# A change to a kernel

A Trainium2 kernel in raw Bass. Each change is traced through the code before it is run; then its result is given, and at the end why.

## The inputs

From the reference program:

~~~python
D_MODEL = 1024
BATCH = 1
SEQ = 512
DEPTH = 2
GRID_W = 64
CTX_LEN = 256
HEAD_DIM = 64
ROPE_THETA = 10000.0
EPS = 1e-6
Q_BLOCK = 128
NEG = -1e30
A_HEADS = 4
A_DQK = 64
A_DV = 2 * A_DQK
B_HEADS = 8
B_KV_HEADS = 2
B_DH = 64
WINDOW = 128
C_HEADS = 8
C_Q_RANK = 256
C_KV_RANK = 128
C_NOPE = 64
C_ROPE = 32
C_DV = 64
D_HEADS = 4
D_DK = 64
D_DV = 128
D_GATE_RANK = 16
D_GATE_TAU = 16.0
D_CHUNK = 64
P_HEADS = 8
P_NKEYS = 128
P_EXPERTS = P_NKEYS * P_NKEYS
P_DKEY = 256
P_TOPK = 16
P_TOK_BLOCK = 128
EVEN_SIZES = (A_HEADS * 2 * A_DQK, A_HEADS * 2 * A_DQK, A_HEADS * A_DV,
              B_HEADS * B_DH, B_KV_HEADS * B_DH, B_KV_HEADS * B_DH)
ODD_SIZES = (C_Q_RANK, C_KV_RANK, C_ROPE,
             D_HEADS * D_DK, D_HEADS * D_DK, D_HEADS * D_DV, D_GATE_RANK, D_GATE_RANK, D_HEADS * D_DV)
EVEN_IN = sum(EVEN_SIZES)
ODD_IN = sum(ODD_SIZES)
kernel_name = "hybrid_diffusion_diffattn_swa_mla_gla_peer"
F32 = jnp.float32
~~~

The reference program's inputs, by name, type and shape:

~~~text
x: float32 [1, 512, 1024]
c: float32 [1, 1024]
ctx: float32 [1, 256, 1024]
c_ctx: float32 [1024]
w_mod: float32 [2, 1024, 6144]
b_mod: float32 [2, 6144]
norm1: float32 [2, 1024]
norm2: float32 [2, 1024]
e_w_in: float32 [1, 1024, 2304]
e_w_out: float32 [1, 1024, 1024]
a_qn: float32 [1, 64]
a_kn: float32 [1, 64]
a_lq1: float32 [1, 64]
a_lk1: float32 [1, 64]
a_lq2: float32 [1, 64]
a_lk2: float32 [1, 64]
a_gn: float32 [1, 128]
b_qn: float32 [1, 64]
b_kn: float32 [1, 64]
b_sink: float32 [1, 8]
o_w_in: float32 [1, 1024, 1984]
o_w_out: float32 [1, 1024, 1024]
c_gq: float32 [1, 256]
c_gkv: float32 [1, 128]
c_wq_up: float32 [1, 256, 768]
c_wkv_up: float32 [1, 128, 1024]
c_qn: float32 [1, 96]
c_kn: float32 [1, 96]
d_wg_f: float32 [1, 16, 256]
d_bg_f: float32 [1, 256]
d_wg_b: float32 [1, 16, 256]
d_bg_b: float32 [1, 256]
d_gn: float32 [1, 128]
p_wq: float32 [2, 1024, 2048]
p_keys: float32 [2, 8, 2, 128, 128]
p_u: float32 [2, 16384, 1024]
p_v: float32 [2, 16384, 1024]
~~~

## The kernel

This version passes the check below. Parts that the changes do not touch are left out, as marked.

~~~python
from contextlib import ExitStack, contextmanager
import numpy as np
import concourse.bass as bass
from concourse import mybir
P = 128
D = 1024
KC = D // P
CTX, SEQ = 256, 512
CT, XT = CTX // P, SEQ // P
NT = CT + XT
TOK = NT * P
BANK = 512
# ... lines 13 to 22 left out
C_HEADS, C_NOPE, C_ROPE, C_DV = 8, 64, 32, 64
# ... lines 24 to 48 left out
class Stage:
# ... lines 50 to 58 left out
    def sb(self, name, shape, dt=F32):
        return self.ctx.enter_context(self.nc.sbuf_tensor(f"{self.name}_{name}", shape, dt))
# ... lines 61 to 63 left out
    def pool_dma_sems(self, m, name, n):
        return [m.ctx.enter_context(self.nc.semaphore(f"{self.name}_{name}{i}")) for i in range(n)]
# ... lines 66 to 70 left out
    def put(self, slot, item):
        self.items.setdefault(slot, []).append(item)
# ... lines 73 to 128 left out
def start(nc, m, a):
    with Stage(nc, "mod") as s:
# ... lines 131 to 137 left out
        with nc.Block() as block:
# ... lines 139 to 144 left out
            def _(act):
# ... lines 146 to 154 left out
                act.dma_start(m.ident[:, :], a["ident"]).then_inc(streams_loaded, 16)
# ... lines 156 to 203 left out
def modulated_norm(nc, m, name, vec, tiles, h_of, prefetch=None, keep=None):
    with Stage(nc, name) as s:
# ... lines 206 to 208 left out
        turned, copied, scaled, kept = s.sem("turned"), s.sem("copied"), s.sem("scaled"), s.sem("kept")
        with nc.Block() as block:
# ... lines 211 to 248 left out
            def _(pe):
                for n, t in enumerate(tiles):
# ... lines 251 to 253 left out
                    for k in range(KC):
                        tr = pe.transpose(m.ps[:, 2 * (n % 2) + k // 4, (k % 4) * P:(k % 4 + 1) * P],
                                          h_of(t)[:, k * P:(k + 1) * P], m.ident[:, :])
                    tr.then_inc(turned, 1)
# ... lines 258 to 349 left out
class InWeights:
# ... lines 351 to 355 left out
    def load(self, sp, n):
        for half in range(2):
            c = 2 * self.ORDER[n] + half
            if c < EVEN_IN // 256:
                sp.dma_start(self.w[:, n % 2, half].rearrange("p k n -> p (k n)"), self.src[c]).then_inc(self.loaded[n % 2], 16)
# ... lines 361 to 387 left out
        scaled, near_ready, rotated, copied = s.sem("scaled"), s.sem("near_ready"), s.sem("rotated"), s.sem("copied")
# ... lines 389 to 509 left out
class Turns:
    def __init__(self, m, s, bank):
        self.m, self.bank = m, bank
# ... lines 513 to 516 left out
        self.turned, self.copied = s.sem("part_turned"), s.sems("part_copied", 2)
        self.rest_turned, self.rest_copied = s.sem("rest_turned"), s.sem("rest_copied")
        self.at = {"turn": Table(), "copy": Table()}
        for n in range(len(self.rest)):
            self.at["turn"].put(3 + 6 * n, n)
            self.at["copy"].put(5 + 6 * n, n)
    def turn(self, pe, part, bank):
        x, blocks = part
        for j in range(blocks):
            tr = pe.transpose(self.m.ps[:, bank, j * P:(j + 1) * P], x[:, j * P:(j + 1) * P], self.m.ident[:, :])
        return tr
    def begin_tensor(self, pe):
        for n, part in enumerate(self.first):
            self.turn(pe, part, n).then_inc(self.turned, 1)
# ... lines 531 to 537 left out
    def tensor(self, pe, slot):
        for n in self.at["turn"](slot):
            if n:
                pe.wait_ge(self.rest_copied, n)
            self.turn(pe, self.rest[n], self.bank).then_inc(self.rest_turned, 1)
# ... lines 543 to 547 left out
class HeadUnits:
    def __init__(self, m, s, units, begin, probs, probsT, width, s_bank, s_banks, t_bank, o_bank):
        self.m, self.units, self.probs, self.probsT = m, units, probs, probsT
# ... lines 551 to 553 left out
        self.turned, self.copied, self.valued, self.taken = (s.sem(x) for x in ("turned", "copied", "valued", "taken"))
        self.width, self.split, self.splits = width, s.sem("split"), 0
        self.S = m.ps[:, s_bank:s_bank + s_banks, :].rearrange("p b n -> p (b n)").rearrange("p (c n) -> p c n", c=2)
        self.T, self.O = m.ps[:, t_bank, :], m.ps[:, o_bank, 0:P]
        names = ("score", "find", "exp", "mix", "turn", "copy", "value", "take")
# ... lines 559 to 561 left out
        for n, (t, i) in enumerate(units):
            b, a_head = begin[n], i < A_HEADS
            parts = [(0 if a_head else c, j) for c in range(1 if a_head else 2) for j in range(len(self.blocks(n)))]
            assert n == 0 or b + 4 > last_turn
            self.at["score"].put(b, n)
            self.at["find"].put(b + 3, n)
            self.at["exp"].put(b + 4, n)
# ... lines 569 to 574 left out
            for first in range(0, len(parts), 4):
                r = len(self.rounds)
                self.rounds.append((n, parts[first:first + 4]))
                for name, d in (("turn", 0), ("copy", 2), ("value", 2)):
# ... lines 579 to 581 left out
            self.at["take"].put(at + 2, n)
# ... lines 583 to 602 left out
        both = banks[0] & banks[1]
# ... lines 604 to 606 left out
    def tensor(self, pe, slot):
        m, KV = self.m, self.m.KV
        for r in self.at["value"](slot):
# ... lines 610 to 612 left out
            if n and r == self.first_round[n]:
                pe.wait_ge(self.taken, n)
            for x, (c, j) in enumerate(parts):
                vals = slice(VA + i * P, VA + (i + 1) * P) if i < A_HEADS else slice(VB + c * B_DH, VB + (c + 1) * B_DH)
                cols = slice(0, A_DV) if i < A_HEADS else slice(c * B_DH, (c + 1) * B_DH)
                mm = pe.matmul(self.O[:, cols], self.probsT[:, r % 2, x * P:(x + 1) * P], KV[:, self.blocks(n)[j], vals],
                               start=(j == 0), stop=(j == last), skip_group_check=True)
            mm.then_inc(self.valued, 1)
        for r in self.at["turn"](slot):
# ... lines 622 to 628 left out
            for x, (c, j) in enumerate(parts):
                tr = pe.transpose(self.T[:, x * P:(x + 1) * P], self.probs[:, c, j * P:(j + 1) * P], m.ident[:, :])
            tr.then_inc(self.turned, 1)
        for n in self.at["score"](slot):
# ... lines 633 to 646 left out
    def vector(self, dve, slot):
        m = self.m
        for n in self.at["take"](slot):
# ... lines 650 to 664 left out
            o.then_inc(self.taken, 1)
        for n in self.at["mix"](slot):
            w = len(self.blocks(n)) * P
            p0, p1 = self.probs[:, 0, 0:w], self.probs[:, 1, 0:w]
# ... lines 669 to 676 left out
        for n in self.at["find"](slot):
# ... lines 678 to 695 left out
    def scalar(self, act, slot):
        m = self.m
        for r in self.at["copy"](slot):
# ... lines 699 to 702 left out
            act.copy(self.probsT[:, r % 2, 0:wide], self.T[:, 0:wide]).then_inc(self.copied, 1)
        for n in self.at["exp"](slot):
# ... lines 705 to 709 left out
            if n >= 2:
                act.wait_ge(self.taken, n - 1)
            for c in range(2):
                e = act.activation(self.probs[:, c, 0:w], self.S[:, c, 0:w], ACT.Exp, bias=self.bias[:, n % 2, c:c + 1],
# ... lines 714 to 719 left out
def context_attention(nc, m, a):
    with Stage(nc, "ca") as s, Stage(nc, "ca0") as s0, Stage(nc, "ca1") as s1:
        mods, turns = Modulation(m, a, s, 1, [0, 1, 2], 8, (0,)), Turns(m, s, 1)
        heads = []
        for t, st in enumerate((s0, s1)):
            heads.append(HeadUnits(m, st, [(t, i) for i in range(2 * A_HEADS)], [12 * n + 6 * t for n in range(2 * A_HEADS)],
                                   st.sb("probs", [P, 2, CT * P]), st.sb("probsT", [P, 2, BANK]), CT * P, 2 + t, 1, 4 + 2 * t, 5 + 2 * t))
# ... lines 727 to 764 left out
def latents(nc, m, a, soft, silu):
    QW, KVW, GW, HN = C_HEADS * C_DQ, C_HEADS * (C_NOPE + C_DV), 2 * G_HEADS * G_DK, C_HEADS
    with Stage(nc, "lt") as s:
# ... lines 768 to 794 left out
        with nc.Block() as block:
            @block.sync
            def _(sp):
                half = GW // 2
# ... lines 799 to 804 left out
                sp.dma_start(gate_bias[:, 0:half], rows(a["d_bg_f"])).then_inc(loaded, 16)
                sp.dma_start(gate_bias[:, half:GW], rows(a["d_bg_b"])).then_inc(loaded, 16)
                sp.wait_ge(cleared, 1)
                sp.dma_start(wg[0:G_RANK, 0:half], a["d_wg_f"][0]).then_inc(loaded, 16)
                sp.dma_start(wg[G_RANK:2 * G_RANK, half:GW], a["d_wg_b"][0]).then_inc(loaded, 16)
            @block.tensor
            def _(pe):
                def turn(t):
# ... lines 813 to 816 left out
                    for n, (c, w) in enumerate(cols):
                        tr = pe.transpose(m.ps[0:w, 0, n * P:(n + 1) * P], m.Z[:, t, c:c + w], m.ident[:, :])
                    tr.then_inc(turned, 1)
# ... lines 820 to 838 left out
                turn(0)
                pe.wait_ge(loaded, 96)
                for t in range(NT):
                    if t + 1 < NT:
                        turn(t + 1)
                    up(t)
            @block.scalar
            def _(act):
# ... lines 847 to 856 left out
                def square(t):
# ... lines 858 to 861 left out
                    act.copy(m.V[:, t, :].rearrange("p (h d) -> p h d", h=HN),
                             kv_heads(t)[:, :, C_NOPE:C_NOPE + C_DV])
# ... lines 864 to 980 left out
class SoonUnits:
    PITCH = 14
    def __init__(self, m, s, first, s_bank, t_bank, o_bank):
        self.m = m
        self.probs = s.sb("probs", [P, 2, NT * P])
        self.top, self.bias, self.den, self.rec = (s.sb(x, [P, 2]) for x in ("top", "bias", "den", "rec"))
        (self.turned, self.copied, self.scored, self.biased, self.exped, self.normed, self.valued, self.taken) = (
            s.sem(x) for x in ("turned", "copied", "scored", "biased", "exped", "normed", "valued", "taken"))
        self.kq = [m.H[0:C_DQ, 2 + r, 0:BANK] for r in range(2)]
        self.probsT = [m.H[:, r, 0:BANK] for r in range(2)]
        self.oT = m.hT[:, 0:4, :]
        self.S = m.ps[:, s_bank:s_bank + 2, :].rearrange("p b n -> p (b n)")[:, 0:NT * P]
        self.T, self.o_bank = m.ps[:, t_bank, :], o_bank
        self.at = {name: Table() for name in ("prepare", "k_copy", "score", "find", "exp", "norm", "turn", "copy", "value", "take")}
        put = lambda name, slot, item: self.at[name].put(slot, item)
        for h in range(C_HEADS):
            b = first + self.PITCH * h
            ready = 0 if h == 0 else b - self.PITCH + 7
            for r in range(2):
                put("prepare", ready + r, (h, r))
                put("k_copy", ready + r + 1, (h, r))
            for x in range(2):
                for name, d in (("score", 0), ("find", 1), ("exp", 3), ("norm", 4)):
                    put(name, b + 4 * x + d, 2 * h + x)
            for i, d in enumerate((5, 9, 11)):
                put("turn", b + d, (h, i))
                put("copy", b + d + 1, (h, i))
                put("value", b + d + 2, (h, i))
            put("take", b + 14, h)
# ... lines 1010 to 1016 left out
    def half(self, h):
        return slice((h % 2) * C_DV, (h % 2 + 1) * C_DV)
    def tensor(self, pe, slot):
        m, K = self.m, C_DQ
        for u in self.at["score"](slot):
# ... lines 1022 to 1029 left out
        for h, r in self.at["prepare"](slot):
# ... lines 1031 to 1033 left out
            for n in range(4):
                tr = pe.transpose(self.T[0:K, n * P:(n + 1) * P], src[4 * r + n], m.ident[:, :])
            tr.then_inc(self.turned, 1)
        for h, i in self.at["turn"](slot):
            pe.wait_ge(self.normed, 2 * h + (1 if i == 0 else 2))
            pe.wait_ge(self.copied, self.turned_at(h, i))
            for n, (x, j) in enumerate(self.blocks(i)):
                tr = pe.transpose(self.T[:, n * P:(n + 1) * P], self.probs[:, x, j * P:(j + 1) * P], m.ident[:, :])
            tr.then_inc(self.turned, 1)
        for h, i in self.at["value"](slot):
            pe.wait_ge(self.copied, self.turned_at(h, i) + 1)
            if h and i == 0:
                pe.wait_ge(self.taken, h)
            for n, (x, j) in enumerate(self.blocks(i)):
                mm = pe.matmul(m.ps[self.half(h), self.o_bank, x * P:(x + 1) * P], m.V[:, j, h * C_DV:(h + 1) * C_DV],
                               self.probsT[(3 * h + i) % 2][:, n * P:(n + 1) * P],
                               start=(j == 0), stop=(j == NT - 1), skip_group_check=True)
            mm.then_inc(self.valued, 1)
    def vector(self, dve, slot):
        m = self.m
        for u in self.at["find"](slot):
# ... lines 1055 to 1059 left out
        for u in self.at["norm"](slot):
# ... lines 1061 to 1064 left out
            dve.tensor_scalar(self.probs[:, u % 2, :], self.probs[:, u % 2, :], self.rec[:, c], None, ALU.mult).then_inc(self.normed, 1)
        for h in self.at["take"](slot):
            dve.wait_ge(self.valued, 3 * h + 3)
            dve.tensor_copy(self.oT[self.half(h), h // 2, :], m.ps[self.half(h), self.o_bank, 0:2 * P]).then_inc(self.taken, 1)
    def scalar(self, act, slot):
        for u in self.at["exp"](slot):
# ... lines 1071 to 1074 left out
            act.activation(self.probs[:, u % 2, :], self.S, ACT.Exp, bias=self.bias[:, c], scale=C_DQ ** -0.5,
                           accum_out=self.den[:, c]).then_inc(self.exped, 1)
        for h, r in self.at["k_copy"](slot):
# ... lines 1078 to 1080 left out
            act.copy(self.kq[r], self.T[0:C_DQ, :]).then_inc(self.copied, 1)
        for h, i in self.at["copy"](slot):
# ... lines 1083 to 1085 left out
            act.copy(self.probsT[(3 * h + i) % 2], self.T).then_inc(self.copied, 1)
class LinearUnits:
# ... lines 1088 to 1090 left out
    def __init__(self, m, a, s, bank, soft, silu):
# ... lines 1092 to 1100 left out
        self.bank = bank
# ... lines 1102 to 1106 left out
        self.at = {name: Table() for name in ("gate", "silu", "sums", "exps", "scale", "turn", "copy", "kv", "update", "product",
                                              "mask", "output", "out_take", "root", "finish")}
        put = lambda name, slot, item: self.at[name].put(slot, item)
        put("gate", self.GATE, 0)
        b = self.SUMS
        for t in range(NT):
# ... lines 1113 to 1115 left out
            if t >= CT:
                put("turn", b + 8, t - CT)
# ... lines 1118 to 1145 left out
    def tensor(self, pe, slot):
        m, KW = self.m, self.KW
        A, B, C, _ = self.banks()
# ... lines 1149 to 1163 left out
        for x in self.at["turn"](slot):
            pe.wait_ge(self.scaled, CT + x + 1)
            for n in range(4):
                d, c = n // 2, n % 2 * P
                pe.transpose(A[:, n * P:(n + 1) * P], self.up[:, d, c:c + P], m.ident[:, :])
                tr = pe.transpose(B[:, n * P:(n + 1) * P], self.down[:, d, c:c + P], m.ident[:, :])
            tr.then_inc(self.turned, 1)
# ... lines 1171 to 1215 left out
    def vector(self, dve, slot):
# ... lines 1217 to 1263 left out
        for _ in self.at["finish"](slot):
# ... lines 1265 to 1267 left out
            for x in range(XT):
                for h in range(G_HEADS):
                    c = slice(C_HEADS * C_DV + h * G_DV, C_HEADS * C_DV + (h + 1) * G_DV)
                    dve.scalar_tensor_tensor(out=m.H[:, x, c], in0=m.H[:, x, c], scalar=self.ss[:, x, h:h + 1],
                                             in1=m.Z[:, CT + x, DR + h * G_DV:DR + (h + 1) * G_DV], op0=ALU.mult, op1=ALU.mult)
    def scalar(self, act, slot):
        m = self.m
        A, B, C, _ = self.banks()
        both = lambda x: x.rearrange("p (d n) -> p d n", d=2)
# ... lines 1277 to 1293 left out
        for x in self.at["out_take"](slot):
# ... lines 1295 to 1299 left out
            act.copy(m.H[:, x, C_HEADS * C_DV:D].rearrange("p (a b v) -> p b a v", b=2, v=G_DV),
# ... lines 1301 to 1347 left out
def expert_numbers(dve, m, layer, t, best, pos, at_, iota, hot, posf, part, partf, num, shift, total, shifted, chosen, exped):
# ... lines 1349 to 1359 left out
    for half in range(2):
        dve.tensor_tensor(hot, iota.unsqueeze(1).broadcast_to([P, SLOTS, TOPK]),
                          partf[:, half, :].unsqueeze(2).broadcast_to([P, SLOTS, TOPK]), ALU.is_equal)
        dve.drain()
        dve.tensor_tensor(h4, h4, halves[:, :, half, :].unsqueeze(2).broadcast_to([P, PH, TOPK, TOPK]), ALU.mult)
        dve.drain()
        dve.tensor_reduce(num[:, half, :], hot, AX.X, ALU.add)
# ... lines 1367 to 1383 left out
def first_choice(nc, m, a, layer, tiles, stream, w_out, first, src_of, h_of, grouped=False):
# ... lines 1385 to 1390 left out
    with Stage(nc, f"fc{layer}") as s:
# ... lines 1392 to 1409 left out
        q_done, qT_ready, scored, taken, claimed = (s.sem(x) for x in ("q_done", "qT_ready", "scored", "taken", "claimed"))
# ... lines 1411 to 1416 left out
        with nc.Block() as block:
# ... lines 1418 to 1442 left out
            def _(pe):
                def turn(n):
                    if grouped:
                        pe.wait_ge(o_ready, n + 1)
                    for k in range(first, KC):
                        tr = pe.transpose(m.ps[:, 2 * n + k // 4, (k % 4) * P:(k % 4 + 1) * P],
                                          src_of(tiles[n])[:, k * P:(k + 1) * P], m.ident[:, :])
                    tr.then_inc(o_turned, 1)
# ... lines 1451 to 1463 left out
                def hturn(n):
                    pe.wait_ge(h_ready, n + 1)
                    for k in range(KC):
                        tr = pe.transpose(m.ps[:, 2 * n + k // 4, (k % 4) * P:(k % 4 + 1) * P],
                                          h_of(tiles[n])[:, k * P:(k + 1) * P], m.ident[:, :])
                    tr.then_inc(h_turned, 1)
# ... lines 1470 to 1479 left out
                def score(u):
# ... lines 1481 to 1483 left out
                    else:
                        pe.wait_ge(taken, u - 1)
                    pe.matmul(m.ps[:, 6 + u % 2, 0:P], qT[:, u % 2, :], w_q[u % RING][:, KC * P:(KC + 1) * P],
                              start=True, stop=True).then_inc(scored, 1)
                for n in range(2):
                    turn(n)
# ... lines 1490 to 1492 left out
                for u in range(NU):
                    query(u)
                    if u:
                        score(u - 1)
                    if u == HTURN:
                        hturn(1)
                score(NU - 1)
            @block.scalar
            def _(act):
# ... lines 1502 to 1515 left out
                def score(u):
                    act.wait_ge(scored, u + 1)
                    dst = sc if u < NH else later
                    act.copy(dst[:, u % NH, :], m.ps[:, 6 + u % 2, 0:P]).then_inc(taken, 1)
# ... lines 1520 to 1530 left out
                for u in range(NU):
                    query(u)
                    if u:
                        score(u - 1)
# ... lines 1535 to 1539 left out
                score(NU - 1)
            @block.vector
            def _(dve):
# ... lines 1543 to 1548 left out
                def norm(n):
# ... lines 1550 to 1577 left out
                norm(0)
                gated(1, 0, BANK, 3)
                gated(1, BANK, D, 4)
                norm(1)
                for h in range(0, NH, 4):
                    dve.wait_ge(taken, h + 4)
# ... lines 1584 to 1597 left out
class LateScores:
    NH = 2 * PH
    def __init__(self, m, a, s, layer, groups, outs, out_slots, begin, pace, turned_of, q_banks, score_banks, place=None):
# ... lines 1601 to 1614 left out
        self.at = {name: Table() for name in ("load", "query", "query_copy", "score", "score_copy", "store")}
        self.copied = {}
        self.buffer = []
        last_use = []
        for g in range(len(groups)):
            for c in range(outs):
                self.add_item(out_slots[g][c], last_use)
            for hh in range(NH):
                u, slot = g * NH + hh, begin[g] + int(pace[g] * hh)
# ... lines 1624 to 1630 left out
                self.at["score"].put(scored, u)
# ... lines 1632 to 1661 left out
    def begin(self, sp):
# ... lines 1663 to 1675 left out
    def tensor(self, pe, slot):
        m = self.m
        nq, ns = len(self.q_banks), len(self.score_banks)
        for u in self.at["score"](slot):
# ... lines 1680 to 1728 left out
class LatentMixer:
    LOAD = 5
    def __init__(self, m, a, s, place, groups, begin, post, pace):
# ... lines 1732 to 1745 left out
        self.heads = HeadUnits(m, s, units, begin, s.sb("probs", [P, 2, NT * P]), s.sb("probsT", [P, 2, BANK]), NT * P, 2, 3, 5, 6)
        put = lambda name, slot, item: self.at[name].put(slot, item)
# ... lines 1748 to 1785 left out
    def begin(self, sp):
        m = self.m
        sp.dma_start(self.shift[:, :], rows(m.mods[0, 0:1, 3 * D:4 * D])).then_inc(self.vec_loaded, 16)
        self.late.begin(sp)
# ... lines 1790 to 1802 left out
    def tensor(self, pe, slot):
        m = self.m
        for g, i, r in self.at["o_turn"](slot):
# ... lines 1806 to 1810 left out
            for k in range(4):
                c = (4 * r + k) * P
                tr = pe.transpose(m.ps[:, 7, k * P:(k + 1) * P], m.R[:, t, c:c + P], m.ident[:, :])
            tr.then_inc(self.o_turned, 1)
# ... lines 1815 to 1828 left out
        for g, i, r in self.at["h_turn"](slot):
# ... lines 1830 to 1833 left out
            for k in range(4):
                c = (4 * r + k) * P
                tr = pe.transpose(m.ps[:, 7, k * P:(k + 1) * P], self.h_of(t)[:, c:c + P], m.ident[:, :])
            tr.then_inc(self.h_turned, 1)
# ... lines 1838 to 1877 left out
    def scalar(self, act, slot):
        m = self.m
        junk = self.hT[:, :, :].rearrange("p k c -> p (k c)")
        for g, i in self.at["gn_root"](slot):
            act.wait_ge(self.heads.taken, 8 * self.first[g + 1])
# ... lines 1883 to 1902 left out
class NextFront:
    CHUNKS, COLS = 8, ODD_IN // 8
    NORM_AT, FIRST, UNIT = (440, 453, 474, 520), 548, 6.5
    VEC_AT = (434, 465)
    def __init__(self, m, a, mixer, added, tiles, s):
# ... lines 1908 to 1913 left out
        probs = mixer.heads.probs[:, :, :].rearrange("p c n -> p (c n)")
        probsT = mixer.heads.probsT[:, :, :].rearrange("p c n -> p (c n)")
        self.h = probs[:, 0:D]
        self.staged = [x[:, 0:n * cols].rearrange("p (x c) -> p x c", c=cols) for x in (probs, probsT)]
# ... lines 1918 to 1924 left out
        self.at = {name: Table() for name in ("vec", "square", "scale", "norm", "shift", "turn", "turned", "load", "unit",
                                              "take", "store")}
        for v, slot in enumerate(self.VEC_AT):
            self.at["vec"].put(slot, v)
        for x, slot in enumerate(self.NORM_AT):
            if x % 2 == 0:
                self.at["scale"].put(slot, x // 2)
            for d, name in ((0, "square"), (3, "norm"), (4, "shift"), (5, "turn"), (7, "turned")):
                self.at[name].put(slot + d, x)
        for c in range(self.CHUNKS):
            for x in range(n):
                j = c * n + x
                slot = self.FIRST + int(self.UNIT * j)
                for part in range(2):
                    self.at["unit"].put(slot + part, (c, x, part))
                self.at["take"].put(slot + 3, (c, x))
# ... lines 1941 to 1948 left out
    def sync(self, sp, slot):
        m = self.m
        for v in self.at["vec"](slot):
            st = 1 - v
            if v == 0:
                sp.wait_ge(self.mixer.heads.taken, len(self.mixer.heads.units))
# ... lines 1955 to 1973 left out
    def tensor(self, pe, slot):
        m, n = self.m, len(self.tiles)
        for x in self.at["turn"](slot):
            pe.wait_ge(self.h_ready, x + 1)
            if x:
                pe.wait_ge(self.h_copied, x)
            for k in range(KC):
                tr = pe.transpose(m.ps[:, 2 + k // 4, k % 4 * P:(k % 4 + 1) * P], self.h[:, k * P:(k + 1) * P], m.ident[:, :])
            tr.then_inc(self.h_turned, 1)
        for c, x, part in self.at["unit"](slot):
            u = c * n + x
            if part == 0:
                pe.wait_ge(self.loaded[c % 2], 16 * (c // 2 + 1))
                pe.wait_ge(self.h_copied, n)
                if u >= 2:
                    pe.wait_ge(self.copied, u - 1)
            for k in range(4 * part, 4 * part + 4):
                mm = pe.matmul(m.ps[:, 4 + u % 2, 0:self.COLS], self.hT[:, x, k, :], self.w[c % 2][:, k * self.COLS:(k + 1) * self.COLS],
                               start=(k == 0), stop=(k == KC - 1))
            if part:
                mm.then_inc(self.done, 1)
                if x == n - 1:
                    pe.drain()
                    pe.sem_inc(self.used, 1)
    def vector(self, dve, slot):
        m = self.m
        for v in self.at["scale"](slot):
            dve.wait_ge(self.vec_loaded, (48, 80)[v])
            dve.scalar_tensor_tensor(out=self.scale, in0=self.scale, scalar=1.0, in1=self.gain, op0=ALU.add, op1=ALU.mult)
            dve.drain()
        for x in self.at["norm"](slot):
            dve.wait_ge(self.sq_done, x + 1)
            dve.reciprocal(self.rms[:, :], self.rms[:, :])
            dve.drain()
            dve.scalar_tensor_tensor(out=self.h, in0=m.R[:, self.tiles[x], :], scalar=self.rms[:, :], in1=self.scale,
                                     op0=ALU.mult, op1=ALU.mult)
        for x in self.at["shift"](slot):
            dve.drain()
            dve.tensor_tensor(self.h, self.h, self.shift, ALU.add).then_inc(self.h_ready, 1)
    def scalar(self, act, slot):
        m, n = self.m, len(self.tiles)
        for x in self.at["square"](slot):
            act.wait_ge(self.added, self.tiles[x] + 1)
            act.wait_ge(self.mixer.heads.taken, len(self.mixer.heads.units))
            if x:
                act.wait_ge(self.h_turned, x)
            act.activation(self.h, m.R[:, self.tiles[x], :], ACT.Square, accum_out=self.rms[:, :])
            act.drain()
            act.activation(self.rms[:, :], self.rms[:, :], ACT.Sqrt, bias=m.eps[:, :], scale=1.0 / D).then_inc(self.sq_done, 1)
        for x in self.at["turned"](slot):
            act.wait_ge(self.h_turned, x + 1)
            act.copy(self.hT[:, x, :, :], m.ps[:, 2:4, :].rearrange("p b (k c) -> p (b k) c", c=P)).then_inc(self.h_copied, 1)
        for c, x in self.at["take"](slot):
            u = c * n + x
            act.wait_ge(self.done, u + 1)
            if c == 0 and x == 0:
                act.wait_ge(self.h_turned, n)
            if c >= 2 and x == 0:
                act.wait_ge(self.stored[c % 2], 16 * (c // 2))
            act.copy(self.staged[c % 2][:, x, :], m.ps[:, 4 + u % 2, 0:self.COLS]).then_inc(self.copied, 1)
class BesideFirst:
    def __init__(self, m, a, s, added, place):
        n = 2 * A_HEADS
        begin = [9 * k for k in range(n)] + [73 + 10 * k for k in range(3 * n)]
        self.mixer = LatentMixer(m, a, s, place, [[0], [1], [2, 3]], begin, [79, 202, 337], [4.4, 4.4, 4.4])
        self.front = NextFront(m, a, self.mixer, added, [0, 1, 2, 3], s)
        self.late = self.mixer.late
    def begin(self, sp):
        self.mixer.begin(sp)
    def sync(self, sp, slot):
        self.mixer.sync(sp, slot)
        self.front.sync(sp, slot)
    def end(self, sp):
        self.front.end(sp)
    def tensor(self, pe, slot):
        self.mixer.tensor(pe, slot)
        self.front.tensor(pe, slot)
    def vector(self, dve, slot):
        self.mixer.vector(dve, slot)
        self.front.vector(dve, slot)
    def scalar(self, act, slot):
# ... lines 2055 to 2061 stand in the diff
        self.top, self.bias, self.den, self.rec, self.rms = (s.sb(x, [P, 2]) for x in ("top", "bias", "den", "rec", "rms"))
        (self.k_turned, self.k_copied, self.scored, self.biased, self.exped, self.normed, self.turned, self.copied, self.valued,
         self.taken) = (s.sem(x) for x in ("k_turned", "k_copied", "scored", "biased", "exped", "normed", "turned", "copied",
                                           "valued", "taken"))
        (self.shift_loaded, self.scales_loaded, self.o_turned, self.o_copied, self.out_taken, self.sq_done, self.h_ready,
         self.h_turned, self.h_copied) = (s.sem(x) for x in ("shift_loaded", "scales_loaded", "o_turned", "o_copied", "out_taken",
                                                             "sq_done", "h_ready", "h_turned", "h_copied"))
        spare = m.K[:, :, :].rearrange("p t d -> p (t d)")
        self.hT = spare[:, 0:2 * D].rearrange("p (k c) -> p k c", c=2 * P)
        self.junk, self.gate, self.scale = spare[:, 0:D], spare[:, 2 * D:3 * D], spare[:, 3 * D:4 * D]
# ... lines 2072 to 2078 stand in the diff
        put = lambda name, slot, item: self.at[name].put(slot, item)
        begin = [self.FIRST + int(self.UNIT * u) for u in range(len(self.units))]
        for u, (h, x) in enumerate(self.units):
# ... lines 2082 to 2095 stand in the diff
            put("o_copy", p + 2 + x, x)
        out_slots = [p + 2 + 3 * k for k in range(KC)]
        for k in range(KC):
            put("out", out_slots[k], k)
        for x in range(2):
            for half in range(2):
                put("out_take", p + 26 + 2 * x + half, (x, half))
            put("square", p + 28 + 2 * x, x)
            put("n2_scale", p + 31 + 2 * x, x)
            put("n2_shift", p + 32 + 2 * x, x)
            for r in range(2):
                put("h_turn", p + 33 + 4 * x + 2 * r, (x, r))
                put("h_copy", p + 35 + 4 * x + 2 * r, (x, r))
        self.late_at = p + self.LATE
        self.late = LateScores(m, a, s, 1, [[CT + 2, CT + 3]], KC, [out_slots], [self.late_at], [4.0],
                               lambda tiles, k: self.hT[:, k, :], [4, 5], [6, 7])
    def blocks(self, r):
        return range(4 * (r % 2), min(4 * (r % 2) + 4, NT))
    def half(self, h):
        return slice((h % 2) * C_DV, (h % 2 + 1) * C_DV)
    def begin(self, sp):
        m = self.m
        sp.dma_start(self.shift, rows(m.mods[1, 0:1, 3 * D:4 * D])).then_inc(self.shift_loaded, 16)
        self.late.begin(sp)
    def sync(self, sp, slot):
        m = self.m
        for _ in self.at["scales"](slot):
            sp.wait_ge(self.k_copied, 2 * C_HEADS)
            sp.dma_start(self.gate, rows(m.mods[1, 0:1, 2 * D:3 * D])).then_inc(self.scales_loaded, 16)
            sp.dma_start(self.scale, rows(m.n2_scale[1])).then_inc(self.scales_loaded, 16)
        self.late.sync(sp, slot)
    def end(self, sp):
        pass
    def tensor(self, pe, slot):
        m, K = self.m, C_DQ
        for r in self.at["value"](slot):
# ... lines 2132 to 2150 stand in the diff
            pe.wait_ge(self.k_copied, 2 * h + 2)
            if u:
                pe.wait_ge(self.exped, u)
            for c, w in ((0, BANK), (BANK, NT * P - BANK)):
                mm = pe.matmul(self.S[:, c:c + w], self.kq[:, (NT + x) * P:(NT + x + 1) * P], self.kq[:, c:c + w], start=True, stop=True)
            mm.then_inc(self.scored, 1)
        for h, r in self.at["prepare"](slot):
            if h or r:
                pe.wait_ge(self.k_copied, 2 * h + r)
            src = [m.K[:, t, h * K:(h + 1) * K] for t in range(NT)] + [m.Qb[:, x, h * K:(h + 1) * K] for x in range(2)]
            for n in range(4):
                tr = pe.transpose(m.ps[0:K, 6, n * P:(n + 1) * P], src[4 * r + n], m.ident[:, :])
            tr.then_inc(self.k_turned, 1)
        for x in self.at["o_turn"](slot):
            if x == 0:
                pe.wait_ge(self.k_copied, 2 * C_HEADS)
            for k in range(4):
                c = C_HEADS * C_DV + k * P
                tr = pe.transpose(m.ps[:, 6 + x, k * P:(k + 1) * P], m.H[:, 2 + x, c:c + P], m.ident[:, :])
            tr.then_inc(self.o_turned, 1)
        for k in self.at["out"](slot):
            self.late.wait_loaded(pe, k)
            if k == 0:
                pe.wait_ge(self.taken, len(self.units))
            if k == 4:
                pe.wait_ge(self.o_copied, 2)
            src = self.oT if k < 4 else self.hT
            for x in range(2):
                for c in range(2):
                    mm = pe.matmul(m.ps[:, 2 + 2 * x + c, :], src[:, k, x * P:(x + 1) * P],
                                   self.late.bufs[self.late.buffer[k]][:, c * BANK:(c + 1) * BANK], start=(k == 0), stop=(k == KC - 1))
            mm.then_inc(self.late.used, 1)
        for x, r in self.at["h_turn"](slot):
            pe.wait_ge(self.h_ready, x + 1)
            if x:
                pe.wait_ge(self.h_copied, r + 1)
            for k in range(4):
                c = (4 * r + k) * P
                tr = pe.transpose(m.ps[:, 6 + r, k * P:(k + 1) * P], m.H[:, 2 + x, c:c + P], m.ident[:, :])
            tr.then_inc(self.h_turned, 1)
        if slot == self.late_at:
            pe.wait_ge(self.h_copied, 4)
        self.late.tensor(pe, slot)
    def vector(self, dve, slot):
        m = self.m
# ... lines 2196 to 2202 stand in the diff
            dve.reciprocal(self.rec[:, c], self.den[:, c])
            dve.drain()
            dve.tensor_scalar(self.probs[:, u % 2, :], self.probs[:, u % 2, :], self.rec[:, c], None, ALU.mult).then_inc(self.normed, 1)
        for u in self.at["find"](slot):
            c = slice(u % 2, u % 2 + 1)
            dve.wait_ge(self.scored, u + 1)
            dve.tensor_reduce(self.top[:, c], self.S, AX.X, ALU.max)
            dve.drain()
            dve.tensor_scalar(self.bias[:, c], self.top[:, c], -C_DQ ** -0.5, None, ALU.mult).then_inc(self.biased, 1)
        for x, half in self.at["out_take"](slot):
            cols, bank = slice(half * BANK, (half + 1) * BANK), m.ps[:, 2 + 2 * x + half, :]
            dve.wait_ge(self.late.used, KC)
            dve.wait_ge(self.scales_loaded, 32)
            dve.tensor_tensor(bank, bank, self.gate[:, cols], ALU.mult)
            dve.drain()
            dve.tensor_tensor(m.R[:, CT + 2 + x, cols], m.R[:, CT + 2 + x, cols], bank, ALU.add).then_inc(self.out_taken, 1)
        for x in self.at["n2_scale"](slot):
            dve.wait_ge(self.sq_done, x + 1)
            dve.reciprocal(self.rms[:, x:x + 1], self.rms[:, x:x + 1])
            dve.drain()
            dve.scalar_tensor_tensor(out=m.H[:, 2 + x, :], in0=m.R[:, CT + 2 + x, :], scalar=self.rms[:, x:x + 1], in1=self.scale,
                                     op0=ALU.mult, op1=ALU.mult)
        for x in self.at["n2_shift"](slot):
            dve.wait_ge(self.shift_loaded, 16)
            dve.drain()
            dve.tensor_tensor(m.H[:, 2 + x, :], m.H[:, 2 + x, :], self.shift, ALU.add).then_inc(self.h_ready, 1)
    def scalar(self, act, slot):
        m = self.m
        for h, r in self.at["k_copy"](slot):
            act.wait_ge(self.k_turned, 2 * h + r + 1)
            if h and r == 0:
                act.wait_ge(self.scored, 2 * h)
            act.copy(self.kq[:, r * BANK:(r + 1) * BANK], m.ps[0:C_DQ, 6, :]).then_inc(self.k_copied, 1)
        for r in self.at["copy"](slot):
            w = len(self.blocks(r)) * P
# ... lines 2238 to 2244 stand in the diff
            if u >= 2:
                act.wait_ge(self.turned, 2 * u - 2)
            act.activation(self.probs[:, u % 2, :], self.S, ACT.Exp, bias=self.bias[:, c], scale=C_DQ ** -0.5,
                           accum_out=self.den[:, c]).then_inc(self.exped, 1)
        for x in self.at["o_copy"](slot):
            act.wait_ge(self.o_turned, x + 1)
            act.copy(self.hT[:, 4:8, x * P:(x + 1) * P], m.ps[:, 6 + x, :].rearrange("p (k c) -> p k c", c=P)).then_inc(self.o_copied, 1)
        for x in self.at["square"](slot):
            act.wait_ge(self.out_taken, 2 * x + 2)
            act.activation(self.junk, m.R[:, CT + 2 + x, :], ACT.Square, accum_out=self.rms[:, x:x + 1])
            act.drain()
            act.activation(self.rms[:, x:x + 1], self.rms[:, x:x + 1], ACT.Sqrt, bias=m.eps[:, :], scale=1.0 / D).then_inc(self.sq_done, 1)
        for x, r in self.at["h_copy"](slot):
            act.wait_ge(self.h_turned, 2 * x + r + 1)
            act.copy(self.hT[:, 4 * r:4 * r + 4, x * P:(x + 1) * P], m.ps[:, 6 + r, :].rearrange("p (k c) -> p k c", c=P))\
                .then_inc(self.h_copied, 1)
        self.late.scalar(act, slot)
class ChoicePlan:
    def __init__(self, T, ready):
        self.sc_load, self.steps, self.exp = Table(), {}, {}
        for t in range(1, T):
            base, quarters = (t - 1) * SLOTS, 4
            free = base + 2
            for q in range(quarters):
                load = max(base + 2, ready(t, q) + 2)
                self.sc_load.put(load, (t, q))
                first = max(free, load + 6)
                for k in range(4):
                    self.steps[first + 2 * k] = 1
                free = first + 8
            rest = 18
            for k in range(rest):
                slot = free + k * (base + SLOTS - 9 - free) // rest
                self.steps[slot] = self.steps.get(slot, 0) + 1
                if k == 9:
                    self.exp[slot + 1] = t
                    shifted = slot
            assert slot > shifted + 1 and slot < base + SLOTS - 2
def run_experts(nc, m, a, layer, tiles, last, make_beside, h_of, mixes, take_at):
    T, t0 = len(tiles), tiles[0]
    NH = 2 * PH
    RING = m.ring.shape[1]
    NQ = NH // 4
    with Stage(nc, f"ex{layer}") as s, Stage(nc, f"bs{layer}") as side:
        ring, landed = m.ring, m.landed
        expert, gates = m.expert, m.gates
        dots = s.sb("dots", [P, 2, SLOTS])
        act_w, weight = s.sb("act_w", [P, 4]), s.sb("weight", [P, 4])
        diag = s.sb("diag", [P, 4, P])
        g = s.sb("g", [P, D])
        dotted, diag_ready, spent = s.sem("dotted"), s.sem("diag_ready"), s.sem("spent")
        claimed, g_loaded = s.sem("claimed"), s.sem("g_loaded")
        summed, mix_taken, added, stored = s.sem("summed"), s.sem("mix_taken"), s.sem("added"), s.sem("stored")
        scores = [m.later_scores(layer)] if layer else [s.sb("sc", [P, NH, NK])[:, :, :], m.later_scores(layer)]
        rest = s.sb("rest", [P, 4, TOPK * TOPK])
        val, pos = m.val, m.pos
        best, at_ = m.best, m.at
        shift = s.sb("shift", [P, PH, TOPK])
        posf = rest[:, 0, :].rearrange("p (h k) -> p h k", k=TOPK)
        partf, num = (rest[:, n, :].rearrange("p (a k) -> p a k", a=2) for n in (1, 2))
        part = rest[:, 3, :].bitcast(U32).rearrange("p (a k) -> p a k", a=2)
        iota, total = m.iota, s.sb("total", [P, PH])
        sc_loaded, sc_read = s.sems("sc_loaded", NQ), s.sem("sc_read")
        shifted, exped, chosen, weighed = s.sem("shifted"), s.sem("exped"), s.sem("chosen"), s.sem("weighed")
        def score_of(t):
            return scores[t % len(scores)]
        beside = make_beside(side, added, (score_of, len(scores), sc_read, t0))
        late = beside.late
        def direct(t):
            return t == 1 or late.place is not None and late.covers(t0 + t)
        def ready(t, q):
            return late.copied[late.last_head(t0 + t, q)] if late.covers(t0 + t) else 0
        plan = ChoicePlan(T, ready)
        loads = [sum(not direct(u) for u in range(1, t + 1)) for t in range(T)]
        head_rest = rest[:, :, 0:NK]
        def flat_scores(t):
            return score_of(t).rearrange("p h k -> p (h k)")
        def mix_banks(t):
            return m.ps[:, 2 * (t % mixes):2 * (t % mixes) + 2, :]
        with nc.Block() as block:
            @block.sync
            def _(sp):
# ... lines 2327 to 2337 left out
                beside.begin(sp)
                load_g(1 if t0 < CT else 0)
                for slot in range(T * SLOTS):
# ... lines 2341 to 2352 left out
                if last:
                    store_out(T - 1)
                    sp.wait_ge(stored, 16 * T)
            @block.gpsimd
            def _(pool):
                for slot in range(EARLY, T * SLOTS):
# ... lines 2359 to 2366 left out
            def _(dve):
                def choose(t):
# ... lines 2369 to 2399 left out
                    for half in range(2):
                        dve.tensor_tensor(hot, iota[:, :].unsqueeze(1).broadcast_to([P, SLOTS, TOPK]),
                                          partf[:, half, :].unsqueeze(2).broadcast_to([P, SLOTS, TOPK]), ALU.is_equal)
                        dve.drain()
                        yield
                        dve.tensor_tensor(h4, h4, halves[:, :, half, :].unsqueeze(2).broadcast_to([P, PH, TOPK, TOPK]), ALU.mult)
                        dve.drain()
                        yield
                        dve.tensor_reduce(num[:, half, :], hot, AX.X, ALU.add)
# ... lines 2409 to 2428 left out
                def take(t):
# ... lines 2430 to 2438 left out
                for slot in range(T * SLOTS):
                    t, n, r = slot // SLOTS, slot % SLOTS, slot % RING
                    if n == 0 and t + 1 < T:
                        steps = choose(t + 1)
                    if t and n == take_at:
                        take(t - 1)
# ... lines 2445 to 2451 left out
                take(T - 1)
            @block.scalar
            def _(act):
# ... lines 2455 to 2457 left out
                for slot in range(T * SLOTS):
# ... lines 2459 to 2462 left out
                    if slot in plan.exp:
                        shift_exp(plan.exp[slot])
# ... lines 2465 to 2471 left out
                    act.activation(diag[:, b, :], m.ident[:, :], ACT.Copy, scale=weight[:, b:b + 1]).then_inc(diag_ready, 1)
            @block.tensor
            def _(pe):
                for slot in range(T * SLOTS):
# ... lines 2476 to 2480 left out
                    for half in range(2):
                        mm = pe.matmul(mix_banks(t)[:, half, :], diag[:, b, :],
                                       ring[:, r, D + half * BANK:D + (half + 1) * BANK],
# ... lines 2484 to 2488 left out
def shape_constants():
# ... lines 2490 to 2505 left out
    return {"tri": tri, "iota": np.arange(TOPK, dtype=np.float32)[None, :], "ident": np.eye(P, dtype=np.float32), "band": band} | rope(B_DH, "rope_ab") | rope(C_ROPE, "rope_c")
def program(nc, a, out):
    with ExitStack() as ctx:
# ... lines 2509 to 2514 left out
        m.R = ctx.enter_context(nc.sbuf_tensor("R", [P, NT, D], F32))
        m.ident = ctx.enter_context(nc.sbuf_tensor("ident_sb", [P, P], F32))
        m.eps = ctx.enter_context(nc.sbuf_tensor("eps", [P, 1], F32))
        m.csil = ctx.enter_context(nc.sbuf_tensor("csil", [P, KC, 6], F32))
        m.ps = ctx.enter_context(nc.psum_tensor("ps", [P, 8, BANK], F32))
# ... lines 2520 to 2539 left out
        with (nc.sbuf_tensor("KV", [P, NT, KV_W], F32) as m.KV, nc.sbuf_tensor("H0", [P, 3, D], F32) as m.H,
              nc.sbuf_tensor("Qc", [P, CT, D], F32) as m.Qc):
            with nc.sbuf_tensor("hT0", [P, KC, TOK], F32) as m.hT:
                with nc.sbuf_tensor("Hn", [P, NT, D], F32) as Hn, Stage(nc, "win0") as s:
# ... lines 2544 to 2552 left out
            with nc.sbuf_tensor("hTc", [P, KC, CT * P], F32) as m.hT, nc.sbuf_tensor("ring0", [P, 8, 2 * D], F32) as m.ring:
# ... lines 2554 to 2557 left out
        with (nc.sbuf_tensor("H", [P, XT, D], F32) as m.H, nc.sbuf_tensor("V", [P, NT, C_HEADS * C_DV], F32) as m.V,
              nc.sbuf_tensor("K", [P, NT, C_HEADS * C_DQ], F32) as m.K, nc.sbuf_tensor("Qb", [P, 2, C_HEADS * C_DQ], F32) as m.Qb):
            h_of = lambda t: m.H[:, t - CT, :]
            with nc.sbuf_tensor("hT1", [P, KC, 2 * P], F32) as m.hT:
                with nc.sbuf_tensor("Z1", [P, NT, ODD_IN], F32) as m.Z:
# ... lines 2563 to 2575 left out
                    with (nc.sbuf_tensor("LG", [P, NT, 2 * G_HEADS * G_DK], F32) as m.LG,
                          nc.sbuf_tensor("Qa", [P, SOON, C_HEADS * C_DQ], F32) as m.Qa):
                        with nc.sbuf_tensor("state", [P, 2, 10, 2 * G_DV], F32) as m.state:
# ... lines 2579 to 2585 left out
                with nc.sbuf_tensor("ring1", [P, 8, 2 * D], F32) as m.ring:
                    m.landed = [ctx.enter_context(nc.semaphore(f"landed1_{r}")) for r in range(8)]
                    first_choice(nc, m, a, 1, SOON_TILES, 0, a["o_w_out"][0], C_HEADS * C_DV // P, h_of, h_of)
                    run_experts(nc, m, a, 1, XTILES, True, lambda s, added, place: LatentPair(m, a, s), h_of, 1, 2)
def kernel(**inputs):
# ... lines 2591 to 2601 left out
    pair = np.arange(B_HEADS).reshape(2, B_HEADS // 2).T.reshape(-1)
# ... lines 2603 to 2619 left out
~~~

## The check

Each version is built for the chip and then run in the instruction-level simulator with its race detector on. The run must end, and the outputs must be finite and agree with the reference within bounds. A version can fail by a data race, a semaphore race, a deadlock, NaN or inf, wrong values, a read of memory that it has not written, or a refusal by the build. The simulator fills memory that was never written with NaN and refuses most reads of bytes that still belong to an earlier tile.

## Change 1, to the kernel above

~~~diff
--- before.py
+++ after.py
@@ -2055,7 +2055,7 @@
         self.mixer.scalar(act, slot)
         self.front.scalar(act, slot)
 class LatentPair:
-    FIRST, UNIT, LATE = 4, 5.5, 44
+    FIRST, UNIT, LATE = 4, 5.5, 42
     def __init__(self, m, a, s):
         self.m, self.a = m, a
         self.kq, self.probs, self.probsT = s.sb("kq", [C_DQ, (NT + 2) * P]), s.sb("probs", [P, 2, NT * P]), s.sb("probsT", [P, 2, BANK])
@@ -2072,7 +2072,7 @@
         self.oT, self.shift = m.hT[:, 0:4, :], m.hT[:, 4:8, :].rearrange("p k c -> p (k c)")
         self.units = [(h, x) for h in range(C_HEADS) for x in range(2)]
         self.S = m.ps[:, 2:4, :].rearrange("p b n -> p (b n)")[:, 0:NT * P]
-        self.T = m.ps[:, 4, :]
+        self.T = [m.ps[:, 4, :], m.ps[:, 7, :]]
         names = ("prepare", "k_copy", "score", "find", "exp", "norm", "turn", "copy", "value", "take", "o_turn", "o_copy", "out",
                  "out_take", "square", "n2_scale", "n2_shift", "h_turn", "h_copy", "scales")
         self.at = {name: Table() for name in names}
@@ -2082,14 +2082,14 @@
             b = begin[u]
             if x == 0:
                 for r in range(2):
-                    put("prepare", b - 4 + 2 * r, (h, r))
-                    put("k_copy", b - 3 + 2 * r, (h, r))
-            for name, d in (("score", 0), ("find", 3), ("exp", 4), ("norm", 6), ("take", 14)):
+                    put("prepare", max(b - 6 + 3 * r, r), (h, r))
+                    put("k_copy", max(b - 3 + 2 * r, 1 + 2 * r), (h, r))
+            for name, d in (("score", 0), ("find", 3), ("exp", 4), ("norm", 6), ("take", 17)):
                 put(name, b + d, u)
             for r in range(2):
-                for name, d in (("turn", 7), ("copy", 9), ("value", 9)):
+                for name, d in (("turn", 7), ("copy", 10), ("value", 10)):
                     put(name, b + d + 3 * r, 2 * u + r)
-        p = begin[-1] + 15
+        p = begin[-1] + 18
         put("scales", p, 0)
         for x in range(2):
             put("o_turn", p + x, x)
@@ -2132,19 +2132,19 @@
             u = r // 2
             h = self.units[u][0]
             pe.wait_ge(self.copied, r + 1)
-            if u and r % 2 == 0:
-                pe.wait_ge(self.taken, u)
+            if u >= 2 and r % 2 == 0:
+                pe.wait_ge(self.taken, u - 1)
             for n, j in enumerate(self.blocks(r)):
-                mm = pe.matmul(m.ps[self.half(h), 5, 0:P], m.V[:, j, h * C_DV:(h + 1) * C_DV], self.probsT[:, r % 2, n * P:(n + 1) * P],
+                mm = pe.matmul(m.ps[self.half(h), 5, u % 2 * P:(u % 2 + 1) * P], m.V[:, j, h * C_DV:(h + 1) * C_DV], self.probsT[:, r % 2, n * P:(n + 1) * P],
                                start=(j == 0), stop=(j == NT - 1), skip_group_check=True)
             mm.then_inc(self.valued, 1)
         for r in self.at["turn"](slot):
             u = r // 2
             pe.wait_ge(self.normed, u + 1)
-            if r:
-                pe.wait_ge(self.copied, r)
+            if r >= 2:
+                pe.wait_ge(self.copied, r - 1)
             for n, j in enumerate(self.blocks(r)):
-                tr = pe.transpose(self.T[:, n * P:(n + 1) * P], self.probs[:, u % 2, j * P:(j + 1) * P], m.ident[:, :])
+                tr = pe.transpose(self.T[r % 2][:, n * P:(n + 1) * P], self.probs[:, u % 2, j * P:(j + 1) * P], m.ident[:, :])
             tr.then_inc(self.turned, 1)
         for u in self.at["score"](slot):
             h, x = self.units[u]
@@ -2196,7 +2196,7 @@
         for u in self.at["take"](slot):
             h, x = self.units[u]
             dve.wait_ge(self.valued, 2 * u + 2)
-            dve.tensor_copy(self.oT[self.half(h), h // 2, x * P:(x + 1) * P], m.ps[self.half(h), 5, 0:P]).then_inc(self.taken, 1)
+            dve.tensor_copy(self.oT[self.half(h), h // 2, x * P:(x + 1) * P], m.ps[self.half(h), 5, u % 2 * P:(u % 2 + 1) * P]).then_inc(self.taken, 1)
         for u in self.at["norm"](slot):
             c = slice(u % 2, u % 2 + 1)
             dve.wait_ge(self.exped, u + 1)
@@ -2238,7 +2238,7 @@
             act.wait_ge(self.turned, r + 1)
             if r >= 2:
                 act.wait_ge(self.valued, r - 1)
-            act.copy(self.probsT[:, r % 2, 0:w], self.T[:, 0:w]).then_inc(self.copied, 1)
+            act.copy(self.probsT[:, r % 2, 0:w], self.T[r % 2][:, 0:w]).then_inc(self.copied, 1)
         for u in self.at["exp"](slot):
             c = slice(u % 2, u % 2 + 1)
             act.wait_ge(self.biased, u + 1)
~~~

### Trace

1. Hunks in order.
- LATE goes 44 to 42.
- `self.T` becomes a list over banks 4 and 7.
- `prepare` moves to `max(b - 6 + 3 * r, r)` and `k_copy` to `max(b - 3 + 2 * r, 1 + 2 * r)`. `take` goes 14 to 17, `copy` and `value` go 9 to 10, and `p` becomes `begin[-1] + 18`.
- The value matmul writes bank 5 columns `u % 2 * P`, with the wait `taken >= u - 1` from u = 2.
- The turn uses `T[r % 2]` and waits `copied >= r - 1` from r = 2.
- The take reads the column half `u % 2` of bank 5.
- The ACT copy reads `T[r % 2]`.

2. Slots. `begin` = 4 + int(5.5u): 4, 9, 15, 20, 26, ..., 81, 86 for u = 0, 1, 2, 3, 4, ..., 14, 15. For h = 0, prepare is at slots 0 and 1, and k_copy at 1 and 3. Score 0 at slot 4 needs `k_copied` 2, which is available. For h = 1 (b = 15), prepare is at 9 and 12, k_copy at 12 and 14, score at 15. k_copy (1,0) waits `scored` 2, given by score 1 at slot 9. For h = 7 (b = 81), prepare is at 75 and 78, k_copy at 78 and 80. Bank 6 is guarded by `pe.wait_ge(self.k_copied, 2 * h + r)`. No cycle appears here, and `kq` is not overwritten before its score is done.

3. Is T safe with two banks? Turn r = 2 writes bank 4 after `copied` 1, that is, after copy 0. Turn r = 3 writes bank 7 after copied 2. Turn 31 waits for copied 30, so copy 29 has finished with bank 7. Since ACT's increments are attached to the copies, these waits are completion waits. The old serial wait is no longer needed, because consecutive turns use different banks.

4. Does anything else use bank 7 meanwhile? `mixes` is 1 for this layer, so the expert sums use banks 0 and 1. Scores use 2 and 3, prepare uses 6, and LateScores' banks 6 and 7 come later. `o_turn` x = 1 writes bank 7 at slot p + 1 = 105. Value 31 stands at slot 99 and waits `copied` 32, so ACT has already read bank 7. Closed by `pe.wait_ge(self.copied, r + 1)` and PE's program order.

5. `probsT` has two slots. Copy r waits `valued >= r - 1`, hence value r - 2 is complete. `probs`: exp u waits `turned >= 2 * u - 2`, which covers both turns of unit u - 2. For u = 2 it needs turned 2, from slots 11 and 14, and exp 2 is at 19. S: score u waits exped u. These buffers hold.

6. Bank 5 accumulation. Unit 0 writes columns 0:128 and unit 1 columns 128:256, both on partitions 0:64, since both belong to head 0. Values run r = 0 at slot 14, 1 at 17, 2 at 19, 3 at 22, 4 at 25, 5 at 28. A group ends before the next starts. The PSUM page of the Trainium skill says `first_mm` clears bits over the whole bank and written quadrants but not data. Unit 1's start therefore clears unit 0's bits only after unit 0's last add, and no sum is lost.

7. Is DVE's read of bank 5 kept apart from PE's next group? Take 0 is at slot 21, waits `valued` 2 and reads `m.ps[0:64, 5, 0:128]`. Value 2 (u = 1) is at slot 19 and writes `m.ps[0:64, 5, 128:256]`. Its only waits are `copied` 3 and, from u = 2, `taken`. The condition `if u >= 2` leaves u = 1 with no `taken` wait at all.

8. Could another chain order take 0 before value 2? Copied 3 comes from copy 2, which needs turned 3, which needs normed 2. Norm 1 is DVE work at slot 15, before take 0 at slot 21, so it does not bring take 0 along. Could a chain hold value 2 after or value 3 before take 0? Take 0 asks only for valued 2. Value 3 needs copied 4, from turn 3, again depending on norm 1. The expert waits that share these queues are left out; the printed chain gives no order.

9. The columns are disjoint, so is it harmless? The PSUM page of the Trainium skill says two engines on one bank and 32-partition quadrant at once collide even at disjoint columns, and that guarding must be by bank and quadrant. Unit 0 and unit 1 share partitions 0:64, hence quadrants 0 and 1. The old `taken >= u` wait covered this and is now one unit short.

10. Middle trip: u = 8, b = 48, h = 4. Value 16 at slot 58 waits taken 7, so take 6 is done. Take 7 at slot 42 + 17 = 59 reads partitions 64:128, while value 16 writes 0:64: different quadrants, no clash. For u = 9, b = 53, value 18 at slot 63 waits taken 8. Take 8 at slot 65 reads 0:64, which value 18 also writes in bank 5. The last pair is the same: value 30 (u = 15) at slot 96 waits taken 15 - 1 = 14, while take 14 at 81 + 17 = 98 is still free; both belong to head 7, partitions 64:128. So each odd unit is exposed, eight times.

11. Same-column reuse: value 4 (u = 2) waits taken 1, so columns 0:128 are free again. Bytes themselves are not overwritten early; the fault is at bank level.

12. Tail. p = 86 + 18 = 104. Take 15 is at 103, and `out` k = 0 at 106 waits taken 16, covering banks 2 to 5. The last h_copy is at p + 41 = 145, and late_at = 146. PE's `h_copied` 4 wait there is met. late_at was 101 + 44 = 145, so the late scores move one slot. The table of ChoicePlan depends on omitted offsets in LateScores; one slot leaves the 18 remaining steps able to share slots, so no refusal is seen.

13. Deadlock check: value 4 at slot 25 waits taken 1, given at 21. Take 1 at 26 needs valued 4 from slot 22. Copy 2 at 19 needs turned 3 from slot 16. Each wait looks to an earlier slot or to same-slot work on another engine that does not look back. Operands stay legal: the transpose and matmul write PSUM within one bank, and 256 columns fit in 512.

14. Weighing: values, bits, slots and T hold. The one fault is that DVE's take of an even unit and PE's value matmuls of the following odd unit touch bank 5 in the same quadrants with no order between them. It would be met first at units 0 and 1. The forecast is a data race by PSUM bank conflict; the remaining doubt is whether the detector judges by bank or only by bytes.

Verdict before the run: it fails with a data race (chance of passing: 17 in 100).

### Result

The version failed with a data race.

~~~text
PsumBankConflict: PSUM bank conflict (core 0): DVE READ(ps) and the earlier PE WRITE(ps) both use PSUM bank 5, partitions 0-31, and nothing orders them: the earlier instruction is PE instruction #5380 and engine DVE is only synchronized with PE instructions through #5372.
Prior Instruction I-33175 :  PE Matmult out=[dt.float32@ps_set+2688:[[4096, 64], [1, 128]]] in=[dt.float32@bs1_probsT_set+384:[[1024, 128], [1, 128]], dt.float32@V_set+1536:[[3072, 128], [1, 64]]] start_tensor_calc=False stop_tensor_calc=False tile_size=(128, 64) tile_position=(0, 0)  update:S[bs1_valued]++1
Current Instruction I-27475 : DVE TensorCopy wait:S[bs1_valued]>=2 out=[dt.float32@hT1_set:[[2048, 64], [1, 128]]] in=[dt.float32@ps_set+2560:[[4096, 64], [1, 128]]]  update:S[bs1_taken]++1
~~~

## Trying a fix

Steps 7 and 9 found this. Take 0 reads from `ps` offset 2560, unit 1's matmul writes from 2688: bank 5, columns 0 and 128, one quadrant. PE needs `taken` u before every unit's first value. Take offset 15 keeps that wait from looking to later slots.

~~~diff
--- before.py
+++ after.py
@@ -2085,5 +2085,5 @@
                     put("prepare", max(b - 6 + 3 * r, r), (h, r))
                     put("k_copy", max(b - 3 + 2 * r, 1 + 2 * r), (h, r))
-            for name, d in (("score", 0), ("find", 3), ("exp", 4), ("norm", 6), ("take", 17)):
+            for name, d in (("score", 0), ("find", 3), ("exp", 4), ("norm", 6), ("take", 15)):
                 put(name, b + d, u)
             for r in range(2):
@@ -2133,6 +2133,6 @@
             h = self.units[u][0]
             pe.wait_ge(self.copied, r + 1)
-            if u >= 2 and r % 2 == 0:
-                pe.wait_ge(self.taken, u - 1)
+            if u and r % 2 == 0:
+                pe.wait_ge(self.taken, u)
             for n, j in enumerate(self.blocks(r)):
                 mm = pe.matmul(m.ps[self.half(h), 5, u % 2 * P:(u % 2 + 1) * P], m.V[:, j, h * C_DV:(h + 1) * C_DV], self.probsT[:, r % 2, n * P:(n + 1) * P],
~~~

Each value group now starts after the previous take, and each take after its own group, so bank 5 alternates between PE and DVE. The new risk is a deadlock: value 2u stands at b + 10 and take u - 1 at b + 9 or b + 10, so the wait looks no further than its own slot, as in the kernel before. The T banks keep their waits. A fault in the later tail could still show, but the printed waits there hold. Chance of passing: 88 in 100.

The patched version passed the check.

The run confirms that this pair is ordered and that the kept T banks bring no reported fault; the patched version was not run on a chip. It cures the fault. "every unit's first value" is too wide: unit 0 waits for none, and an even unit's previous take reads another head's partitions, so for it `u - 1` would do. "one quadrant" should be two, partitions 0:64. Given up: the loosened wait, which leaves the column halves without use. Take offset 15 was not tested alone.

## Why change 1 failed

The PSUM page of the Trainium skill sets the rule: a TensorE write and a VectorE read in one bank and quadrant at once raise `PSUM_COLLISION` and mostly give the reader wrong data, disjoint columns or not. Before the change, `if u and r % 2 == 0: pe.wait_ge(self.taken, u)` gave the order. A chip would be harmed when the two overlap in time; not run.

The trace in hindsight. The forecast was right. Steps 7 to 9 decided it, and they hold. The slots 19 and 21, the partitions 0:64 and the eight exposed odd units recount correctly. Step 12's remark on ChoicePlan rested on left-out lines of `LateScores`, and step 8 left the unseen expert waits open. The failing run settles that these gave no order for the reported pair, and it settles step 14's doubt: the detector reports overlap by bank and partitions although the columns differ. The pairs of step 10 for later odd units stay likely, since the message names only the first. The patched version passed with LATE, the prepare slots and the two T banks as the change set them, so steps 2 to 5 and 12 met no fault there.

To carry over. When a PSUM accumulator is doubled and its release wait loosened by one unit, check that the two halves lie in different banks or different 32-partition quadrants, or that some other chain of waits still orders the accesses. Disjoint columns of one bank and quadrant still need an order between TensorE's write and VectorE's read.
